# A change to a kernel

A Trainium2 kernel in raw Bass. Each change is traced through the code before it is run; then its result is given, and at the end why.

## The inputs

From the reference program:

~~~python
D_MODEL = 1024
BATCH = 1
SEQ = 256
DEPTH = 4
N_MIXERS = 3
N_MLA = (DEPTH + 2) // 3
N_MOBA = (DEPTH + 1) // 3
N_SSD = DEPTH // 3
NORM_EPS = 1e-6
NEG_INF = -1e30
MAX_POS_OFFSET = 4096
MLA_HEADS = 16
MLA_Q_RANK = 256
MLA_KV_RANK = 256
MLA_NOPE = 128
MLA_ROPE = 64
MLA_V = 128
ROPE_BASE = 10000.0
ATTN_QBLOCK = 128
MOBA_HEADS = 8
MOBA_HEAD_DIM = D_MODEL // MOBA_HEADS
MOBA_BLOCK = 256
MOBA_TOPK = 3
MOBA_QCHUNK = 16
REL_BUCKETS = 32
REL_MAX_DIST = 128
SSD_INNER = 2 * D_MODEL
SSD_HEAD_DIM = 64
SSD_HEADS = SSD_INNER // SSD_HEAD_DIM
SSD_GROUPS = 2
SSD_HEADS_PER_GROUP = SSD_HEADS // SSD_GROUPS
SSD_STATE = 128
SSD_CONV = 4
SSD_CONV_DIM = SSD_INNER + 2 * SSD_GROUPS * SSD_STATE
SSD_IN_DIM = SSD_INNER + SSD_CONV_DIM + SSD_HEADS
SSD_CHUNK = 128
MLP_HIDDEN = 4 * D_MODEL
kernel_name = 'hybrid_mla_moba_ssd_trunk'
~~~

The reference program's inputs, by name, type and shape:

~~~text
x: float32 [1, 256, 1024]
positions: int32 [1, 256]
norm_mix: float32 [4, 1024]
norm_mlp: float32 [4, 1024]
norm_final: float32 [1024]
rel_bias: float32 [32, 8]
mla_w_in: float32 [2, 1024, 576]
mla_q_norm: float32 [2, 256]
mla_w_uq: float32 [2, 256, 3072]
mla_kv_norm: float32 [2, 256]
mla_w_ukv: float32 [2, 256, 4096]
mla_w_o: float32 [2, 2048, 1024]
moba_w_qkv: float32 [1, 1024, 3072]
moba_w_o: float32 [1, 1024, 1024]
ssd_w_in: float32 [1, 1024, 4640]
ssd_conv_w: float32 [1, 4, 2560]
ssd_conv_b: float32 [1, 2560]
ssd_dt_bias: float32 [1, 32]
ssd_a_log: float32 [1, 32]
ssd_d: float32 [1, 32]
ssd_norm: float32 [1, 2048]
ssd_w_out: float32 [1, 2048, 1024]
mlp_w1: float32 [4, 1024, 4096]
mlp_w2: float32 [4, 4096, 1024]
~~~

## The kernel

This version passes the check below. Parts that the changes do not touch are left out, as marked.

~~~python
import math
from contextlib import ExitStack
import numpy as np
import concourse.bass as bass
from concourse import mybir
F32 = mybir.dt.float32
F32R = mybir.dt.float32r
I32 = mybir.dt.int32
ALU = mybir.AluOpType
ACT = mybir.ActivationFunctionType
AX = mybir.AxisListType
P = 128
SEQ = 256
T = SEQ // P
DM = 1024
KD = DM // P
# ... lines 17 to 24 left out
AHEAD = 3
MLA_H, NOPE, ROPE, VD, QR, KVR = 16, 128, 64, 128, 256, 256
MLA_GRP = 4
MLA_SCALE = (NOPE + ROPE) ** -0.5
MOBA_H, MOBA_D = 8, 128
MOBA_SCALE = MOBA_D ** -0.5
BUCKETS, MAX_DIST = 32, 128
SSD_IN, SSD_HD, SSD_H, SSD_G, SSD_N, SSD_CONV = 2048, 64, 32, 2, 128, 4
# ... lines 33 to 51 left out
        half = BUCKETS // 2
# ... lines 53 to 58 left out
class Jobs:
    def __init__(self, bank_ready, bank_free):
        self.bank_ready, self.bank_free = bank_ready, bank_free
        self.at = {}
# ... lines 63 to 65 left out
    def add(self, key, bank=None, ready=None, freed=None):
        b = (self.last + 1) % 4 if bank is None else bank
        self.last = b
        if ready is None:
            self.n_ready[b] += 1
            ready = (self.bank_ready[b], self.n_ready[b])
        if freed is None:
            self.n_free[b] += 1
            freed = (self.bank_free[b], self.n_free[b])
        assert key not in self.at, key
        self.at[key] = (b, ready, freed, self.prev_freed[b])
        self.prev_freed[b] = freed
def build(nc, A, out, stages):
    ctx = ExitStack()
    with ctx:
        def sb(name, shape, dt=F32, c=ctx):
            return c.enter_context(nc.sbuf_tensor(name, shape, dt))
        def sem(name):
            return ctx.enter_context(nc.semaphore(name))
# ... lines 85 to 90 left out
        xn = sb("xn", [P, T, DM])
# ... lines 92 to 94 left out
        ident = sb("ident", [P, P])
        mask = sb("mask", [P, 384])
        junk = sb("junk", [P, DM])
# ... lines 98 to 100 left out
        neghalf = sb("neghalf", [P, 4])
        acc = [[ctx.enter_context(nc.psum_tensor(f"acc{t}{h}", [P, 512], F32)) for h in range(2)] for t in range(T)]
        bank = [ctx.enter_context(nc.psum_tensor(f"bank{b}", [P, 512], F32)) for b in range(4)]
        raw_loaded = [sem(f"raw_loaded{s}") for s in range(SLOTS)]
        w_hi_done = [sem(f"w_hi_done{s}") for s in range(SLOTS)]
        w_split = [sem(f"w_split{s}") for s in range(SLOTS)]
        w_used = [sem(f"w_used{s}") for s in range(SLOTS)]
        bank_ready = [sem(f"bank_ready{b}") for b in range(4)]
        bank_free = [sem(f"bank_free{b}") for b in range(4)]
        ident_loaded = sem("ident_loaded")
        mask_loaded = sem("mask_loaded")
        x_loaded = [sem(f"x_loaded{t}") for t in range(T)]
        x_ready = sem("x_ready")
        gain_loaded = sem("gain_loaded")
        ssq_done = sem("ssq_done")
        ms_done = sem("ms_done")
        rstd_done = sem("rstd_done")
        xn_done = sem("xn_done")
        pool_const = sem("pool_const")
        h_hi_done = sem("h_hi_done")
        acc_done = sem("acc_done")
        relu_done = sem("relu_done")
        usq_done = sem("usq_done")
        uhi_done = sem("uhi_done")
        ulo_done = sem("ulo_done")
        out_stored = sem("out_stored")
        dve_seq = sem("dve_seq")
# ... lines 128 to 137 left out
        drow = sb("drow", [ZT, 2])
        drows = sb("drows", [ZT, 2, SSD_HD])
        scol = sb("scol", [P, P + ZT])
# ... lines 141 to 147 stand in the diff
        with ExitStack() as stage:
            relu = sb("relu", [P, 2, 512], F32, stage)
            rsq = sb("rsq", [P, 2, 512], F32, stage)
            uhi = sb("uhi", [P, 2, 2, SEQ], F32R, stage)
            ulo = sb("ulo", [P, 2, 2, SEQ], F32R, stage)
        cn = xn[:, :, 0:QR + KVR]
        ropa, ropb, qp = (xn[:, :, n:n + 256].rearrange("p t (h d) -> p t h d", h=MLA_GRP) for n in (512, 768, 0))
        with ExitStack() as stage:
# ... lines 156 to 173 left out
                invf = sb("invf", [P, ROPE // 2], F32, mla)
                ang = sb("ang", [P, 4, T, ROPE // 2], F32, mla)
            bias = sb("bias", [P, MOBA_H, 384], F32, stage)
# ... lines 177 to 208 stand in the diff
        mla_sems = {L: {n: sem(f"{n}_{L}") for n in
                        ("c_ssq_done", "c_ms_done", "c_rstd_done", "cn_done", "c_hi_done", "kp_done", "q_roped")}
                    for kind, L, i in stages if kind == "mla"}
        rope_loaded = sem("rope_loaded")
        qkvg_loaded = sem("qkvg_loaded")
        ang_done = sem("ang_done")
        sin_done = sem("sin_done")
        bias_dram = nc.dram_tensor("bias_rows", (MOBA_H, P, 384), F32, kind="Internal").ap()
        rel_loaded = sem("rel_loaded")
        brow_stored = sem("brow_stored")
        bias_loaded = sem("bias_loaded")
        units, first = [], {}
        def unit(key, a, b, *srcs):
            first[key] = len(units)
            units.append((a, b, srcs))
        def rows(w, lo, hi):
            return w[lo:hi, :].rearrange("(k p) n -> p k n", p=P)
        def cols(w, lo, hi):
            return w[:, lo:hi].rearrange("(k p) n -> p k n", p=P)
        def used(key):
            return w_used[first[key] % SLOTS], first[key] // SLOTS + 1
        jobs = Jobs(bank_ready, bank_free)
# ... lines 231 to 243 left out
        def plan_attn(L, heads, piece, w_o):
            for h in range(heads + 1):
# ... lines 246 to 250 left out
                if 1 <= h <= heads:
                    jobs.add(("O", L, h - 1))
                last = heads // 2 - 1
# ... lines 254 to 260 stand in the diff
                     cols(A["mla_w_uq"][i], MLA_GRP * (NOPE + ROPE) * g, MLA_GRP * (NOPE + ROPE) * (g + 1)))
                jobs.add(("qpe", L, g))
            if q == 1:
                jobs.add(("qn", L, g, 0))
                jobs.add(("qn", L, g, 1), ready=used(("uq", L, g)))
# ... lines 266 to 301 left out
            plan_attn(L, MOBA_H, lambda h: plan_moba_piece(L, h + 1) if h < MOBA_H - 1 else None, A["moba_w_o"][0])
        def plan_ssd(L):
            w = A["ssd_w_in"][0]
# ... lines 305 to 341 stand in the diff
        stage_unit = {}
        for j, (kind, L, i) in enumerate(stages):
# ... lines 344 to 354 left out
        for j, (kind, L, i) in enumerate(stages):
# ... lines 356 to 368 left out
        def open_job(te, key):
            b, _, _, before = jobs.at[key]
            if before:
                te.wait_ge(*before)
            return bank[b]
        def job_ready(eng, key):
            eng.wait_ge(*jobs.at[key][1])
            return bank[jobs.at[key][0]]
        def ready(key):
            return jobs.at[key][1][0]
        def freed(key):
            return jobs.at[key][2][0]
        def job_copied(eng, key):
            eng.wait_ge(*jobs.at[key][2])
        split_to = {"act": 0, "dve": 0}
        def act_splits(act, key, ahead=AHEAD):
            while split_to["act"] < min(first.get(key, key) + ahead + 1, len(units)):
                n = split_to["act"]
                s, k = n % SLOTS, n // SLOTS
                e = units[n][0] * units[n][1]
                act.wait_ge(raw_loaded[s], raw_count[n])
                if k:
                    act.wait_ge(w_used[s], k)
                nc.scalar.activation(whi[:, s, :e], raw[:, s, :e], ACT.Copy).then_inc(w_hi_done[s], 1)
                split_to["act"] += 1
        def dve_splits(dve, key, ahead=AHEAD):
            while split_to["dve"] < min(first.get(key, key) + ahead + 1, len(units)):
                n = split_to["dve"]
                s, k = n % SLOTS, n // SLOTS
                e = units[n][0] * units[n][1]
                dve.wait_ge(w_hi_done[s], k + 1)
                nc.vector.tensor_tensor(wlo[:, s, :e], raw[:, s, :e], whi[:, s, :e].bitcast(F32),
                                        ALU.subtract).then_inc(w_split[s], 1)
                split_to["dve"] += 1
        dve_count = [0]
        def link(dve, ins):
            dve_count[0] += 1
            ins.then_inc(dve_seq, 1)
            dve.wait_ge(dve_seq, dve_count[0])
# ... lines 408 to 413 left out
        def tok(t):
            return slice(t * P, (t + 1) * P)
# ... lines 416 to 510 left out
        def pe_tr(te, j, t, halves=(0, 1)):
# ... lines 512 to 518 left out
        def tile_ready(te, j, t, halves=(0, 1)):
# ... lines 520 to 529 left out
        def pe_channels(te, ps, key, width, parts=None):
# ... lines 531 to 576 left out
        def pe_out(te, key, lhs, first_unit, last_unit, tiles=range(T)):
# ... lines 578 to 584 left out
        def pe_out_last(te, keys, lhs, lhs_ready, j, begun=False):
# ... lines 586 to 628 left out
        acc_rounds, rounds = {}, 0
        for j, (kind, L, i) in enumerate(stages):
# ... lines 631 to 679 left out
        for kind, L, i in stages:
# ... lines 681 to 887 left out
        def pe_mla(te, j, L):
# ... lines 889 to 934 left out
            def qk_waits(h):
                g, hh = h // 4, h % 4
# ... lines 937 to 963 left out
        def dve_mla(dve, j, L, i):
# ... lines 965 to 981 left out
            for t in range(T):
                src = ps[:, t * ROPE:(t + 1) * ROPE].unsqueeze(1)
# ... lines 984 to 1021 left out
        def act_moba_piece(act, L, h):
# ... lines 1023 to 1032 left out
            nc.scalar.activation(kT[:, h % 2, 0, :], ps[:, SEQ:2 * SEQ], ACT.Copy).then_inc(freed(key), 1)
# ... lines 1034 to 1052 left out
        def pe_bias(te):
# ... lines 1054 to 1056 left out
            nc.tensor.matmul(ps[0:MOBA_H, 0:384], relx[:], onehot[:], start=True, stop=True).then_inc(ready("bias"), 1)
        def dve_bias(dve):
            ps = job_ready(dve, "bias")
            nc.vector.tensor_copy(biasrow[:], ps[0:MOBA_H, 0:384]).then_inc(freed("bias"), 1)
        def pool_bias_store(pool):
            job_copied(pool, "bias")
            pool.dma_start(bias_dram, biasrow[:].unsqueeze(1).to_broadcast([MOBA_H, P, 384])).then_inc(brow_stored, 16)
        def pool_bias_load(pool, j):
            pool.wait_ge(brow_stored, 16)
            wait_x(pool, j, T - 1)
            for dst, off, n in ((bias[:, :, P:3 * P], P - 1, 2 * P), (bias[:, :, 0:P], 2 * P - 1, P)):
# ... lines 1068 to 1073 stand in the diff
                pe_channels(te, open_job(te, key), key, units[first[key]][1])
            pe_first_channels(te, j, ["dt", ("cv", 0)])
            te.wait_ge(ssd_loaded, 96)
            te.wait_ge(drows_done, 1)
            ps = open_job(te, "scol")
# ... lines 1079 to 1093 stand in the diff
                    te.wait_ge(silu_done, 2)
                    ps = open_job(te, "cb")
                    for g in range(SSD_G):
                        for c in range(T):
                            i = g * T + c
# ... lines 1099 to 1157 stand in the diff
                    te.wait_ge(glo_done, n + 1)
# ... lines 1159 to 1165 stand in the diff
            v = dtv[0:SSD_H]
            act_splits(act, "dt")
            act.wait_ge(ssd_loaded, 96)
            nc.scalar.activation(headc[:, 2:3], headc[:, 1:2], ACT.Exp).then_inc(da_done, 1)
            act.wait_ge(dt_abs, 1)
            nc.scalar.activation(v[:, EXP, :], v[:, U, :], ACT.Exp, scale=-1.0).then_inc(dt_exp, 1)
            act.wait_ge(dt_u, 1)
            nc.scalar.activation(v[:, LN, :], v[:, U, :], ACT.Ln).then_inc(dt_ln, 1)
            ps = job_ready(act, "scol")
            nc.scalar.activation(scol[:, 0:116], ps[:, 0:116], ACT.Copy)
# ... lines 1176 to 1184 stand in the diff
                s = n % 2
                if n >= 2:
                    act.wait_ge(silu_done, n - 1)
                nc.scalar.activation(cvin[:, s, :, SSD_CONV - 1:], ps[:].rearrange("p (i n) -> p i n", i=2), ACT.Copy)
                for i in range(2):
                    tile = 16 + 2 * n + i if n < 2 else 2 * (n - 2) + i
                    ins = nc.scalar.activation(cacc[:, s, i, :], ps[:, i * SEQ:(i + 1) * SEQ], ACT.Identity,
                                               bias=scol[:, 80 + tile:81 + tile], scale=scol[:, 60 + tile:61 + tile])
# ... lines 1193 to 1220 stand in the diff
                for i in range(2):
# ... lines 1222 to 1256 stand in the diff
            nc.vector.tensor_copy(drows[:], drow[:].unsqueeze(2).to_broadcast([ZT, 2, SSD_HD])).then_inc(drows_done, 1)
            nc.vector.memset(cvin[:, :, :, 0:SSD_CONV - 1], 0.0)
            dve_splits(dve, "dt")
            ps = job_ready(dve, "dt")
            nc.vector.tensor_scalar(v[:, DT, :], ps[0:SSD_H, 0:SEQ], headc[:, 0:1], None, ALU.add).then_inc(freed("dt"), 1)
# ... lines 1262 to 1272 left out
            link(dve, nc.vector.tensor_tensor(v[:, LN, :], v[:, LN, :], v[:, DEC, :], ALU.add))
            link(dve, nc.vector.tensor_tensor(v[:, LN, :], v[:, LN, :], v[:, DD, :], ALU.mult))
            link(dve, nc.vector.tensor_tensor(v[:, LN, :], v[:, LN, :], v[:, EXP, :], ALU.mult))
            nc.vector.scalar_tensor_tensor(out=v[:, DTO, :], in0=v[:, DT, :], scalar=0.0, in1=v[:, LN, :], op0=ALU.max,
# ... lines 1277 to 1287 stand in the diff
                s = n % 2
                for tap in range(SSD_CONV - 2, -1, -1):
                    for i in range(2):
                        tile = 16 + 2 * n + i if n < 2 else 2 * (n - 2) + i
                        ins = nc.vector.scalar_tensor_tensor(out=cacc[:, s, i, :], in0=cvin[:, s, i, tap:tap + SEQ],
                                                             scalar=scol[:, 20 * tap + tile:20 * tap + tile + 1],
                                                             in1=cacc[:, s, i, :], op0=ALU.mult, op1=ALU.add)
                    if tap:
                        link(dve, ins)
                ins.then_inc(conv_done, 1)
            def diffs(q):
# ... lines 1299 to 1328 stand in the diff
                    tile = 2 * n + i
# ... lines 1330 to 1337 stand in the diff
                dve.wait_ge(ghi_done, n + 1)
                for i in range(2):
                    ins = nc.vector.scalar_tensor_tensor(out=glo[:, n % 2, i, :], in0=gy[:, n % 2, i, :],
                                                         scalar=scol[:, 100 + 2 * n + i:101 + 2 * n + i],
                                                         in1=ghi[:, n % 2, i, :].bitcast(F32), op0=ALU.mult,
                                                         op1=ALU.subtract)
                ins.then_inc(glo_done, 1)
            def mean_square(g):
# ... lines 1346 to 1447 stand in the diff
            for t in range(T):
                ins = nc.vector.tensor_scalar(ang[:, 0, t, :], invf[:], pos_f[:, t:t + 1], None, ALU.mult)
            link(dve, ins)
# ... lines 1451 to 1461 left out
        def act_angles(act):
            act.wait_ge(ang_done, 1)
            nc.scalar.activation(csn[:, :, 1, 0, :], ang[:, 2], ACT.Sin, scale=-1.0).then_inc(sin_done, 1)
# ... lines 1465 to 1469 left out
        def _(sp):
            def gains(j):
# ... lines 1472 to 1475 left out
                if j == NN - 1:
                    src = A["norm_final"].unsqueeze(0)
                else:
                    kind, L, _ = stages[j]
                    src = A["norm_mlp" if kind == "mlp" else "norm_mix"][L:L + 1, :]
                sp.dma_start(gbc[:], src.to_broadcast([P, DM])).then_inc(gain_loaded, 16)
            sp.dma_start(x[:, 0, :], A["x"][0, tok(0), :]).then_inc(x_loaded[0], 16)
# ... lines 1483 to 1485 left out
            for n, (a, b, srcs) in enumerate(units):
# ... lines 1487 to 1494 left out
                for i, src in enumerate(srcs):
                    dst = raw[:, s, :a * b].rearrange("p (a b) -> p a b", a=a)[:, :, i * w:(i + 1) * w]
# ... lines 1497 to 1561 left out
        def _(dve):
            if "moba" in kinds and not bias_in_mla:
                dve_bias(dve)
            for j in range(NN):
# ... lines 1566 to 1570 left out
                kind, L, i = stages[j]
# ... lines 1572 to 1610 left out
~~~

## The check

Each version is built for the chip and then run in the instruction-level simulator with its race detector on. The run must end, and the outputs must be finite and agree with the reference within bounds. A version can fail by a data race, a semaphore race, a deadlock, NaN or inf, wrong values, a read of memory that it has not written, or a refusal by the build. The simulator fills memory that was never written with NaN and refuses most reads of bytes that still belong to an earlier tile.

## Change 1, to the kernel above

~~~diff
--- before.py
+++ after.py
@@ -141,7 +141,7 @@
         upper = sb("upper", [P, P])
         ones = sb("ones", [P, 1])
         headc = sb("headc", [SSD_H, 4])
-        tokv = sb("tokv", [P, 6, SSD_H])
+        tokv = sb("tokv", [P, 5, SSD_H])
         g_ms = sb("g_ms", [P, SSD_G, T])
         g_rstd = sb("g_rstd", [P, SSD_G, T])
         kp = sb("kp", [P, T, 4, ROPE])
@@ -177,32 +177,32 @@
         dtv = xn[:].rearrange("p t (a n) -> p (t a) n", n=SEQ)
         xdt = xn[:, 0, :].rearrange("p (c n) -> p c n", c=T)
         dxdt = xn[:, 1, 0:512]
-        prevT = xn[:, 1, 512:1024]
-        y_sb = junk[:].rearrange("p (c n) -> p c n", c=T)
+        cross = junk[:].rearrange("p (h n) -> p h n", h=8)
         with ExitStack() as stage:
             xsT = sb("xsT", [P, ZT, SEQ], F32, stage)
             BT = sb("BT", [P, SSD_G, SEQ], F32, stage)
             CT = sb("CT", [P, SSD_G, SEQ], F32, stage)
-            Btok = sb("Btok", [P, SSD_G, P], F32, stage)
+            cbx = sb("cbx", [P, SSD_G, P], F32, stage)
             cbm = sb("cbm", [P, SSD_G, T, P], F32, stage)
             dec = sb("dec", [P, 4, 8, P], F32, stage)
             with ExitStack() as conv_stage:
                 cvin = sb("cvin", [P, 2, 2, SEQ + SSD_CONV - 1], F32, conv_stage)
                 cacc = sb("cacc", [P, 2, 2, SEQ], F32, conv_stage)
+            ghi = sb("ghi", [P, 2, 2, SEQ], F32R, stage)
+            glo = sb("glo", [P, 2, 2, SEQ], F32R, stage)
+            gsq = sb("gsq", [P, 512], F32, stage)
+            gss = [xn[:, 1, 512:1024], sb("gss", [P, 512], F32, stage)[:]]
             gy = sb("gy", [P, 2, 2, SEQ], F32, stage)
             sz = sb("sz", [P, 2, 2, SEQ], F32, stage)
-            gsq = sb("gsq", [P, 512], F32, stage)
-            gss = sb("gss", [P, 512], F32, stage)
-            ghi = sb("ghi", [P, 2, 2, SEQ], F32R, stage)
-            glo = sb("glo", [P, 2, 2, SEQ], F32R, stage)
         acs_dram = nc.dram_tensor("acs_rows", (SSD_H, SEQ), F32, kind="Internal").ap()
         if "ssd" in kinds:
             (ssd_loaded, upper_loaded, acs_stored, dt_abs, dt_exp, dt_u, dt_ln, dt_out, da_done, acs_done, dec_io,
              drows_done, conv_done, silu_done, dec_diff, dec_exp, dec_ready, dx_done, g_done, gsq_done, gadd_done,
-             ghi_done, glo_done, gms_done, grstd_done, ssd_half, tokv_done) = (sem(n) for n in (
+             ghi_done, glo_done, gms_done, grstd_done, ssd_half, tokv_done, cross_loaded, cross_exp,
+             cross_ready) = (sem(n) for n in (
                  "ssd_loaded upper_loaded acs_stored dt_abs dt_exp dt_u dt_ln dt_out da_done acs_done dec_io "
                  "drows_done conv_done silu_done dec_diff dec_exp dec_ready dx_done g_done gsq_done gadd_done "
-                 "ghi_done glo_done gms_done grstd_done ssd_half tokv_done").split())
+                 "ghi_done glo_done gms_done grstd_done ssd_half tokv_done cross_loaded cross_exp cross_ready").split())
             dec_loaded = [sem(f"dec_loaded{b}") for b in range(4)]
         at_sems = {L: {n: sem(f"{n}_{L}") for n in ("scores_masked", "exp_done", "probs_normed", "o_hi_done")}
                    for kind, L, i in stages if kind in ("mla", "moba")}
@@ -254,7 +254,7 @@
                 for p in [(h - 4) // 2] if 4 <= h < heads and h % 2 == 0 else [last - 1, last] if h == heads else []:
                     unit(("wo", L, p), 2, DM, rows(w_o, 2 * P * p, 2 * P * (p + 1)))
                 step_unit[L, h] = len(units) - 1
-        out_units = {0: [], 1: [0, 1], 2: [2, 3], 3: [], 4: [4, 5, 6, 7]}
+        out_units = {0: [], 1: [0, 1], 2: [2, 3], 3: [4, 5, 6, 7]}
         def plan_mla_piece(L, i, g, q):
             if q == 0:
                 unit(("uq", L, g), 2, MLA_GRP * (NOPE + ROPE),
@@ -305,37 +305,38 @@
             dt_col = SSD_IN + SSD_XBC
             unit("dt", KD, SSD_H, cols(w, dt_col, dt_col + SSD_H))
             jobs.add("dt", ready=used("dt"))
+            def gate_unit(n, bank=None):
+                unit(("z", n), KD, 256, cols(w, 256 * n, 256 * (n + 1)))
+                jobs.add(("z", n), bank, ready=used(("z", n)))
+            def turned_inputs(q):
+                jobs.add(("xT", q, 0), 2)
+                jobs.add(("xT", q, 1), 3)
             for n in range(10):
                 c = SSD_IN + (SSD_IN + 256 * n if n < 2 else 256 * (n - 2))
                 unit(("cv", n), KD, 256, cols(w, c, c + 256))
-                jobs.add(("cv", n), ready=used(("cv", n)))
+                jobs.add(("cv", n), {8: 1, 9: 2}.get(n), ready=used(("cv", n)))
                 if n == 0:
                     jobs.add("scol")
                 if n == 4:
                     jobs.add("tokv")
                     jobs.add("cb")
-                    jobs.add("Btok")
-            for q in range(5):
-                if q < 4:
-                    jobs.add(("xT", q, 0))
-                    jobs.add(("xT", q, 1))
+                    jobs.add("cbx")
+                if n in (5, 7):
+                    gate_unit((n - 5) // 2)
+                if n == 7:
+                    turned_inputs(0)
+            for q in range(4):
                 if q:
-                    jobs.add(("yT", q - 1, 0))
-                    jobs.add(("yT", q - 1, 1))
-                if q < 4:
-                    for u in range(2):
-                        n = 2 * q + u
-                        unit(("z", n), KD, 256, cols(w, 256 * n, 256 * (n + 1)))
-                        jobs.add(("z", n), ready=used(("z", n)))
-                        if u == 0:
-                            jobs.add(("st", q))
-                    jobs.add(("yd", q, 0))
-                    jobs.add(("yo", q))
-                    jobs.add(("yd", q, 1))
-                if q in (2, 4):
-                    jobs.add(("ss", q // 2 - 1))
+                    gate_unit(2 * q, 2)
+                    gate_unit(2 * q + 1, 3)
+                jobs.add(("y", 2 * q), 0)
+                jobs.add(("y", 2 * q + 1), 1)
+                if q < 3:
+                    turned_inputs(q + 1)
                 for n in out_units[q]:
                     unit(("so", L, n), 2, DM, rows(A["ssd_w_out"][0], 256 * n, 256 * (n + 1)))
+                if q >= 2:
+                    jobs.add(("ss", q - 2), 3)
         bias_in_mla = "moba" in kinds and kinds[0] == "mla"
         if "moba" in kinds and not bias_in_mla:
             jobs.add("bias")
@@ -1068,6 +1069,11 @@
                 src = bass.AP(bias_dram.tensor, off, [[383, P], [P * 384, MOBA_H], [1, n]])
                 pool.dma_start(dst, src).then_inc(bias_loaded, 16)
         DT, EXP, U, LN, DD, DEC, DTO, ACS = range(8)
+        so_of = {L: {n: ("so", L, n) for n in range(8)} for kind, L, i in stages if kind == "ssd"}
+        split_early, split_late = {}, {}
+        for so in so_of.values():
+            split_early = {1: so[1], 2: ("z", 5), 3: ("z", 7)}
+            split_late = {1: ("z", 5), 2: so[3], 3: so[5]}
         def pe_ssd(te, j, L):
             def proj(key):
                 wait_unit(te, key)
@@ -1079,15 +1085,47 @@
             nc.tensor.transpose(ps[:, 0:116], crows[0:116, :], ident[0:116, 0:116])
             nc.tensor.transpose(ps[:, P:P + ZT], drows[:].rearrange("p a b -> p (a b)"),
                                 ident[0:ZT, 0:ZT]).then_inc(ready("scol"), 1)
+            def scan(n):
+                q = n // 2
+                ps = open_job(te, ("y", n))
+                for i in range(2):
+                    hh = [4 * (n % 2) + 2 * i + a for a in range(2)]
+                    ch = [slice(h * SSD_HD, (h + 1) * SSD_HD) for h in hh]
+                    dst = [ps[a * SSD_HD:(a + 1) * SSD_HD, i * SEQ:(i + 1) * SEQ] for a in range(2)]
+                    for a in range(2):
+                        nc.tensor.matmul(dst[a][:, tok(0)], xdt[:, 0, ch[a]], dec[:, (2 * q) % 4, hh[a], :],
+                                         start=True, stop=True)
+                    for a in range(2):
+                        nc.tensor.matmul(dst[a][:, tok(1)], xdt[:, 1, ch[a]], dec[:, (2 * q + 1) % 4, hh[a], :],
+                                         start=True, stop=False)
+                    for a in range(2):
+                        mm = nc.tensor.matmul(dst[a][:, tok(1)], dxdt[:, ch[a]], cross[:, hh[a], :],
+                                              start=False, stop=True)
+                mm.then_inc(ready(("y", n)), 1)
+            def turn_inputs(q):
+                te.wait_ge(silu_done, 2 + 2 * q + 2)
+                for c in range(T):
+                    ps = open_job(te, ("xT", q, c))
+                    for i in range(4):
+                        mm = nc.tensor.transpose(ps[:, i * P:(i + 1) * P], xsT[:, 4 * q + i, tok(c)], ident[:])
+                    mm.then_inc(ready(("xT", q, c)), 1)
+            def sums(g):
+                te.wait_ge(gadd_done, 3 * (g + 1))
+                ps = open_job(te, ("ss", g))
+                for t in range(T):
+                    for i in range(2):
+                        mm = nc.tensor.matmul(ps[:, t:t + 1], gss[g][:, i * SEQ + t * P:i * SEQ + (t + 1) * P],
+                                              ones[:, 0:1], start=i == 0, stop=i == 1)
+                mm.then_inc(ready(("ss", g)), 1)
             for n in range(10):
                 if n:
                     proj(("cv", n))
                 if n == 4:
                     te.wait_ge(dt_out, 1)
                     te.wait_ge(acs_done, 1)
-                    te.wait_ge(dec_io, 2)
+                    te.wait_ge(dec_io, 1)
                     ps = open_job(te, "tokv")
-                    for i, (row, c) in enumerate(((DTO, 0), (DTO, 1), (ACS, 0), (ACS, 1), (DEC, 0), (DEC, 1))):
+                    for i, (row, c) in enumerate(((DTO, 0), (DTO, 1), (ACS, 0), (ACS, 1), (DEC, 0))):
                         mm = nc.tensor.transpose(ps[:, i * SSD_H:(i + 1) * SSD_H], dtv[0:SSD_H, row, tok(c)],
                                                  ident[0:SSD_H, 0:SSD_H])
                     mm.then_inc(ready("tokv"), 1)
@@ -1099,59 +1137,28 @@
                             mm = nc.tensor.matmul(ps[:, i * P:(i + 1) * P], BT[:, g, tok(c)], CT[:, g, tok(c)],
                                                   start=True, stop=True)
                     mm.then_inc(ready("cb"), 1)
-                    ps = open_job(te, "Btok")
+                    ps = open_job(te, "cbx")
                     for g in range(SSD_G):
-                        mm = nc.tensor.transpose(ps[:, g * P:(g + 1) * P], BT[:, g, tok(0)], ident[:])
-                    mm.then_inc(ready("Btok"), 1)
-            job_copied(te, "Btok")
-            def ydiag(q, c):
-                te.wait_ge(dec_ready, 2 * q + c + 1)
-                job_copied(te, ("xT", q, c))
-                ps = open_job(te, ("yd", q, c))
-                for hh in range(8):
-                    mm = nc.tensor.matmul(ps[:, hh * SSD_HD:(hh + 1) * SSD_HD], dec[:, (2 * q + c) % 4, hh, :],
-                                          xdt[:, c, hh * SSD_HD:(hh + 1) * SSD_HD], start=True, stop=True)
-                mm.then_inc(ready(("yd", q, c)), 1)
-            def sums(g):
-                te.wait_ge(gadd_done, 4 * (g + 1))
-                ps = open_job(te, ("ss", g))
-                for t in range(T):
-                    for i in range(2):
-                        mm = nc.tensor.matmul(ps[:, t:t + 1], gss[:, i * SEQ + t * P:i * SEQ + (t + 1) * P],
-                                              ones[:, 0:1], start=i == 0, stop=i == 1)
-                mm.then_inc(ready(("ss", g)), 1)
-            for q in range(5):
-                if q < 4:
-                    te.wait_ge(silu_done, 2 + 2 * q + 2)
-                    for c in range(T):
-                        ps = open_job(te, ("xT", q, c))
-                        for i in range(4):
-                            mm = nc.tensor.transpose(ps[:, i * P:(i + 1) * P], xsT[:, 4 * q + i, tok(c)], ident[:])
-                        mm.then_inc(ready(("xT", q, c)), 1)
+                        mm = nc.tensor.matmul(ps[:, g * P:(g + 1) * P], BT[:, g, tok(0)], CT[:, g, tok(1)],
+                                              start=True, stop=True)
+                    mm.then_inc(ready("cbx"), 1)
+                if n in (5, 7):
+                    proj(("z", (n - 5) // 2))
+                if n == 7:
+                    turn_inputs(0)
+            for q in range(4):
                 if q:
-                    job_copied(te, ("yd", q - 1, 0))
-                    job_copied(te, ("yd", q - 1, 1))
-                    for u in range(2):
-                        ps = open_job(te, ("yT", q - 1, u))
-                        for i in range(2):
-                            for c in range(T):
-                                mm = nc.tensor.transpose(ps[:, i * SEQ + c * P:i * SEQ + (c + 1) * P],
-                                                         y_sb[:, c, (2 * u + i) * P:(2 * u + i + 1) * P], ident[:])
-                        mm.then_inc(ready(("yT", q - 1, u)), 1)
-                if q < 4:
                     proj(("z", 2 * q))
-                    te.wait_ge(dx_done, q + 1)
-                    ps = open_job(te, ("st", q))
-                    nc.tensor.matmul(ps[:], Btok[:, q // 2, :], dxdt, start=True, stop=True).then_inc(ready(("st", q)), 1)
                     proj(("z", 2 * q + 1))
-                    job_copied(te, ("st", q))
-                    ydiag(q, 0)
-                    ps = open_job(te, ("yo", q))
-                    nc.tensor.matmul(ps[:], CT[:, q // 2, tok(1)], prevT, start=True,
-                                     stop=True).then_inc(ready(("yo", q)), 1)
-                    ydiag(q, 1)
-                if q == 2:
-                    sums(0)
+                job_copied(te, ("xT", q, 0))
+                job_copied(te, ("xT", q, 1))
+                te.wait_ge(dx_done, q + 1)
+                te.wait_ge(dec_ready, 2 * (q + 1))
+                te.wait_ge(cross_ready, q + 1)
+                scan(2 * q)
+                scan(2 * q + 1)
+                if q < 3:
+                    turn_inputs(q + 1)
                 for n in out_units[q]:
                     if n >= 6:
                         break
@@ -1159,7 +1166,8 @@
                     if n == 4:
                         te.wait_ge(ssd_half, 2 * T)
                     pe_out(te, ("so", L, n), (ghi[:, n % 2], glo[:, n % 2]), n % 4 == 0, n % 4 == 3)
-            sums(1)
+                if q >= 2:
+                    sums(q - 2)
             pe_out_last(te, [("so", L, n) for n in (6, 7)], [(ghi[:, n % 2], glo[:, n % 2]) for n in (6, 7)],
                         [[(glo_done, n + 1)] for n in (6, 7)], j)
         def act_ssd(act, j, L):
@@ -1176,9 +1184,27 @@
             nc.scalar.activation(scol[:, P:P + ZT], ps[:, P:P + ZT], ACT.Copy).then_inc(freed("scol"), 1)
             job_copied(act, "scol")
             dst = [BT, CT] + [xsT[:, 2 * n:2 * n + 2, :] for n in range(ZT // 2)]
+            def decays(q):
+                for c in range(T):
+                    b = (2 * q + c) % 4
+                    act.wait_ge(dec_diff, 2 * q + c + 1)
+                    for hh in range(8):
+                        ins = nc.scalar.activation(dec[:, b, hh, :], dec[:, b, hh, :], ACT.Exp, scale=-1.0,
+                                                   bias=tokv[:, 2 + c, 8 * q + hh:8 * q + hh + 1])
+                    ins.then_inc(dec_exp, 1)
+            def cross_decay(q):
+                act.wait_ge(cross_loaded, 16 * (q + 1))
+                nc.scalar.activation(cross, cross, ACT.Exp, scale=-1.0).then_inc(cross_exp, 1)
             def silu(n):
                 act.wait_ge(conv_done, n + 1)
                 nc.scalar.activation(dst[n][:] if n < 2 else dst[n], cacc[:, n % 2], ACT.Silu).then_inc(silu_done, 1)
+            def gate_silu(n):
+                act_splits(act, ("z", n), AHEAD if n < 2 else 0)
+                ps = job_ready(act, ("z", n))
+                if n >= 2:
+                    act.wait_ge(g_done, n - 1)
+                nc.scalar.activation(sz[:, n % 2].rearrange("p a b -> p (a b)"), ps[:],
+                                     ACT.Silu).then_inc(freed(("z", n)), 1)
             for n in range(10):
                 act_splits(act, ("cv", n))
                 ps = job_ready(act, ("cv", n))
@@ -1193,28 +1219,26 @@
                 ins.then_inc(freed(("cv", n)), 1)
                 if n == 1:
                     act.wait_ge(acs_done, 1)
-                    for i in range(2):
-                        ins = nc.scalar.activation(v[:, DEC, tok(i)], v[:, ACS, tok(i)], ACT.Exp,
-                                                   bias=v[:, ACS, P - 1:P] if i == 0 else 0.0,
-                                                   scale=-1.0 if i == 0 else 1.0).then_inc(dec_io, 1)
+                    nc.scalar.activation(v[:, DEC, tok(0)], v[:, DEC, tok(0)], ACT.Exp).then_inc(dec_io, 1)
                 if n:
                     silu(n - 1)
                 if n == 4:
-                    ps = job_ready(act, "Btok")
-                    nc.scalar.activation(Btok[:].rearrange("p a b -> p (a b)"), ps[:, 0:SSD_G * P],
-                                         ACT.Copy).then_inc(freed("Btok"), 1)
+                    ps = job_ready(act, "cbx")
+                    nc.scalar.activation(cbx[:].rearrange("p a b -> p (a b)"), ps[:, 0:SSD_G * P],
+                                         ACT.Copy).then_inc(freed("cbx"), 1)
+                if n in (5, 7):
+                    gate_silu((n - 5) // 2)
+                if n == 5:
+                    decays(0)
+                    cross_decay(0)
             silu(9)
             act.wait_ge(silu_done, 10)
-            def decays(q):
-                for c in range(T):
-                    b = (2 * q + c) % 4
-                    act.wait_ge(dec_diff, 2 * q + c + 1)
-                    nc.scalar.activation(dec[:, b], dec[:, b], ACT.Exp).then_inc(dec_exp, 1)
             def gate_square(n):
                 act.wait_ge(g_done, n + 1)
-                if n:
-                    act.wait_ge(gadd_done, n)
-                nc.scalar.activation(gsq[:], gy[:, n % 2].rearrange("p a b -> p (a b)"), ACT.Square).then_inc(gsq_done, 1)
+                if n % 4 > 1:
+                    act.wait_ge(gadd_done, n - 1 - n // 4)
+                nc.scalar.activation(gsq[:] if n % 4 else gss[n // 4], gy[:, n % 2].rearrange("p a b -> p (a b)"),
+                                     ACT.Square).then_inc(gsq_done, 1)
             def gate_hi(n):
                 if n >= 2:
                     act.wait_ge(*used(("so", L, n - 2)))
@@ -1222,35 +1246,19 @@
                     ins = nc.scalar.activation(ghi[:, n % 2, i, :], gy[:, n % 2, i, :], ACT.Copy,
                                                scale=scol[:, 100 + 2 * n + i:101 + 2 * n + i])
                 ins.then_inc(ghi_done, 1)
-            decays(0)
-            for q in range(5):
-                if 0 < q < 4:
-                    for n in (2 * q - 2, 2 * q - 1):
-                        gate_square(n)
-                        gate_hi(n)
-                if q == 4:
-                    gate_square(6)
-                    gate_square(7)
-                    act_splits(act, ("so", L, 4))
-                    gate_hi(6)
-                    gate_hi(7)
+            for q in range(1, 5):
+                for n in (2 * q - 2, 2 * q - 1):
+                    gate_square(n)
+                    gate_hi(n)
                 if q < 4:
-                    for u in range(2):
-                        n = 2 * q + u
-                        act_splits(act, ("z", n), AHEAD - 1)
-                        ps = job_ready(act, ("z", n))
-                        nc.scalar.activation(sz[:, n % 2].rearrange("p a b -> p (a b)"), ps[:],
-                                             ACT.Silu).then_inc(freed(("z", n)), 1)
-                        if u == 0:
-                            ps = job_ready(act, ("st", q))
-                            nc.scalar.activation(prevT, ps[:], ACT.Copy).then_inc(freed(("st", q)), 1)
-                    ps = job_ready(act, ("yd", q, 0))
-                    nc.scalar.activation(y_sb[:, 0, :], ps[:], ACT.Copy).then_inc(freed(("yd", q, 0)), 1)
-                    act_splits(act, ("z", 2 * q + 1))
-                if q < 3:
-                    decays(q + 1)
-                for n in out_units[q]:
-                    act_splits(act, ("so", L, n), AHEAD - 1)
+                    cross_decay(q)
+                    if q < 3:
+                        decays(q + 1)
+                    act_splits(act, split_early[q], 0)
+                    gate_silu(2 * q)
+                    gate_silu(2 * q + 1)
+                    act_splits(act, split_late[q], 0)
+            act_splits(act, ("so", L, 7), AHEAD - 1)
         def dve_ssd(dve, j, L):
             v = dtv[0:SSD_H]
             dve.wait_ge(ssd_loaded, 96)
@@ -1277,11 +1285,13 @@
                                            op1=ALU.add).then_inc(dt_out, 1)
             dve.wait_ge(dt_out, 1)
             dve.wait_ge(da_done, 1)
-            link(dve, nc.vector.tensor_scalar(v[:, DD, :], v[:, DTO, :], headc[:, 2:3], -1.0, ALU.mult, ALU.mult))
+            link(dve, nc.vector.tensor_scalar(v[:, DD, :], v[:, DTO, :], headc[:, 2:3], None, ALU.mult))
             for c in range(T):
                 ins = nc.vector.tensor_tensor_scan(v[:, ACS, tok(c)], ones[0:SSD_H, :].to_broadcast([SSD_H, P]), v[:, DD, tok(c)], 0.0, ALU.mult,
                                                    ALU.add)
-            ins.then_inc(acs_done, 1)
+            link(dve, ins)
+            nc.vector.tensor_scalar(v[:, DEC, tok(0)], v[:, ACS, tok(0)], v[:, ACS, P - 1:P], None,
+                                    ALU.subtract).then_inc(acs_done, 1)
             def conv(n):
                 dve_splits(dve, ("cv", n))
                 job_copied(dve, ("cv", n))
@@ -1299,30 +1309,66 @@
                 for c in range(T):
                     b = (2 * q + c) % 4
                     dve.wait_ge(dec_loaded[b], 16 * (q // 2 + 1))
-                    for hh in range(8):
-                        ins = nc.vector.tensor_scalar(dec[:, b, hh, :], dec[:, b, hh, :],
-                                                      tokv[:, 2 + c, 8 * q + hh:8 * q + hh + 1], 0.0, ALU.subtract,
-                                                      ALU.min)
-                    ins.then_inc(dec_diff, 1)
+                    nc.vector.tensor_tensor(dec[:, b], dec[:, b],
+                                            tokv[:, 2 + c, 8 * q:8 * q + 8].unsqueeze(2).to_broadcast([P, 8, P]),
+                                            ALU.max).then_inc(dec_diff, 1)
             def decay_cb(q, c):
                 b = (2 * q + c) % 4
                 dve.wait_ge(dec_exp, 2 * q + c + 1)
                 nc.vector.tensor_tensor(dec[:, b], dec[:, b], cbm[:, q // 2, c, :].unsqueeze(1).to_broadcast([P, 8, P]),
                                         ALU.mult).then_inc(dec_ready, 1)
+            def cross_cb(q):
+                dve.wait_ge(cross_exp, q + 1)
+                nc.vector.tensor_tensor(cross, cross, cbx[:, q // 2, :].unsqueeze(1).to_broadcast([P, 8, P]),
+                                        ALU.mult).then_inc(cross_ready, 1)
+            def scaled_inputs(q):
+                hs = slice(8 * q, 8 * q + 8)
+                if q:
+                    dve.wait_ge(*jobs.at["y", 2 * q - 1][1])
+                for c in range(T):
+                    ps = job_ready(dve, ("xT", q, c))
+                    nc.vector.tensor_tensor(xdt[:, c, :].rearrange("p (h d) -> p h d", h=8),
+                                            ps[:].rearrange("p (h d) -> p h d", h=8),
+                                            tokv[:, c, hs].unsqueeze(2).to_broadcast([P, 8, SSD_HD]),
+                                            ALU.mult).then_inc(freed(("xT", q, c)), 1)
+                job_copied(dve, ("xT", q, 0))
+                nc.vector.tensor_tensor(dxdt.rearrange("p (h d) -> p h d", h=8),
+                                        xdt[:, 0, :].rearrange("p (h d) -> p h d", h=8),
+                                        tokv[:, 4, hs].unsqueeze(2).to_broadcast([P, 8, SSD_HD]),
+                                        ALU.mult).then_inc(dx_done, 1)
+            def gate_sum(n):
+                g = n // 4
+                if n % 4 == 0:
+                    return
+                dve.wait_ge(gsq_done, n + 1)
+                if n % 4 > 1:
+                    dve.wait_ge(gadd_done, n - 1 - g)
+                nc.vector.tensor_tensor(gss[g], gss[g], gsq[:], ALU.add).then_inc(gadd_done, 1)
             for n in range(10):
                 conv(n)
                 if n == 4:
                     ps = job_ready(dve, "tokv")
                     nc.vector.tensor_copy(tokv[:].rearrange("p a b -> p (a b)"),
-                                          ps[:, 0:6 * SSD_H]).then_inc(freed("tokv"), 1)
+                                          ps[:, 0:5 * SSD_H]).then_inc(freed("tokv"), 1)
                     job_copied(dve, "tokv")
                     dve.wait_ge(upper_loaded, 16)
                     ps = job_ready(dve, "cb")
                     nc.vector.tensor_tensor(cbm[:].rearrange("p g c l -> p (g c) l"), ps[:].rearrange("p (a l) -> p a l", a=4),
                                             upper[:].unsqueeze(1).to_broadcast([P, 4, P]), ALU.mult).then_inc(freed("cb"), 1)
-            job_copied(dve, "cb")
+                if n == 4:
+                    diffs(0)
+                if n in (5, 7):
+                    dve_splits(dve, ("z", (n - 5) // 2))
+                if n == 7:
+                    job_copied(dve, "cb")
+                    job_copied(dve, "cbx")
+                    decay_cb(0, 0)
+                    decay_cb(0, 1)
+                    cross_cb(0)
+                if n == 8:
+                    scaled_inputs(0)
             def gate(n):
-                ps = job_ready(dve, ("yT", n // 2, n % 2))
+                ps = job_ready(dve, ("y", n))
                 if n >= 2:
                     dve.wait_ge(glo_done, n - 1)
                 for i in range(2):
@@ -1330,8 +1376,8 @@
                     ins = nc.vector.scalar_tensor_tensor(out=gy[:, n % 2, i, :], in0=xsT[:, tile, :],
                                                          scalar=scol[:, P + tile:P + tile + 1],
                                                          in1=ps[:, i * SEQ:(i + 1) * SEQ], op0=ALU.mult, op1=ALU.add)
-                ins.then_inc(freed(("yT", n // 2, n % 2)), 1)
-                job_copied(dve, ("yT", n // 2, n % 2))
+                ins.then_inc(freed(("y", n)), 1)
+                job_copied(dve, ("y", n))
                 job_copied(dve, ("z", n))
                 nc.vector.tensor_tensor(gy[:, n % 2], gy[:, n % 2], sz[:, n % 2], ALU.mult).then_inc(g_done, 1)
             def gate_lo(n):
@@ -1346,102 +1392,69 @@
                 ps = job_ready(dve, ("ss", g))
                 nc.vector.tensor_scalar(g_ms[:, g, :], ps[:, 0:T], SSD_G / SSD_IN, EPS, ALU.mult,
                                         ALU.add).then_inc(freed(("ss", g)), 1)
-            for q in range(5):
+            def half_residual():
+                dve.wait_ge(grstd_done, 1)
+                for t in range(T):
+                    if t == 0:
+                        dve.wait_ge(acc_done, acc_rounds[j])
+                    else:
+                        dve.wait_ge(*used(("so", L, 3)))
+                    for half in range(2):
+                        c = slice(512 * half, 512 * half + 512)
+                        nc.vector.scalar_tensor_tensor(out=x[:, t, c], in0=acc[t][half][:],
+                                                       scalar=g_rstd[:, 0, t:t + 1], in1=x[:, t, c], op0=ALU.mult,
+                                                       op1=ALU.add).then_inc(ssd_half, 1)
+            for q in range(1, 5):
                 if q < 4:
-                    hs = slice(8 * q, 8 * q + 8)
-                    if q:
-                        dve.wait_ge(dx_done, q)
-                    for c in range(T):
-                        ps = job_ready(dve, ("xT", q, c))
-                        nc.vector.tensor_tensor(xdt[:, c, :].rearrange("p (h d) -> p h d", h=8),
-                                                ps[:].rearrange("p (h d) -> p h d", h=8),
-                                                tokv[:, c, hs].unsqueeze(2).to_broadcast([P, 8, SSD_HD]),
-                                                ALU.mult).then_inc(freed(("xT", q, c)), 1)
-                if q:
-                    gate(2 * q - 2)
-                    gate(2 * q - 1)
+                    scaled_inputs(q)
+                for n in (2 * q - 2, 2 * q - 1):
+                    gate(n)
+                for n in (2 * q - 2, 2 * q - 1):
+                    gate_sum(n)
+                    gate_lo(n)
                 if q < 4:
-                    job_copied(dve, ("xT", q, 0))
-                    nc.vector.tensor_tensor(dxdt.rearrange("p (h d) -> p h d", h=8),
-                                            xdt[:, 0, :].rearrange("p (h d) -> p h d", h=8),
-                                            tokv[:, 4, hs].unsqueeze(2).to_broadcast([P, 8, SSD_HD]),
-                                            ALU.mult).then_inc(dx_done, 1)
-                if q == 0:
-                    diffs(0)
-                    decay_cb(0, 0)
-                    decay_cb(0, 1)
-                if q == 4:
-                    dve_splits(dve, ("so", L, 4))
-                if q:
-                    gate_lo(2 * q - 2)
-                    gate_lo(2 * q - 1)
-                if q == 3:
-                    dve.wait_ge(grstd_done, 1)
-                    for t in range(T):
-                        if t == 0:
-                            dve.wait_ge(acc_done, acc_rounds[j])
-                        else:
-                            dve.wait_ge(*used(("so", L, 3)))
-                        for half in range(2):
-                            c = slice(512 * half, 512 * half + 512)
-                            nc.vector.scalar_tensor_tensor(out=x[:, t, c], in0=acc[t][half][:],
-                                                           scalar=g_rstd[:, 0, t:t + 1], in1=x[:, t, c], op0=ALU.mult,
-                                                           op1=ALU.add).then_inc(ssd_half, 1)
-                if q < 4:
-                    dve_splits(dve, ("z", 2 * q), AHEAD - 1)
-                    dve_splits(dve, ("z", 2 * q + 1), AHEAD - 1)
                     if q < 3:
                         diffs(q + 1)
-                    ps = job_ready(dve, ("yo", q))
-                    nc.vector.tensor_tensor(y_sb[:, 1, :].rearrange("p (h d) -> p h d", h=8),
-                                            ps[:].rearrange("p (h d) -> p h d", h=8),
-                                            tokv[:, 5, hs].unsqueeze(2).to_broadcast([P, 8, SSD_HD]),
-                                            ALU.mult).then_inc(freed(("yo", q)), 1)
-                    job_copied(dve, ("yo", q))
-                    ps = job_ready(dve, ("yd", q, 1))
-                    nc.vector.tensor_tensor(y_sb[:, 1, :], ps[:], y_sb[:, 1, :], ALU.add).then_inc(freed(("yd", q, 1)), 1)
+                    cross_cb(q)
                     if q < 3:
                         decay_cb(q + 1, 0)
                         decay_cb(q + 1, 1)
-                    dve_splits(dve, ("z", 2 * q + 1))
-                if q == 2:
-                    mean_square(0)
-                if q == 4:
-                    mean_square(1)
-                for n in out_units[q]:
-                    dve_splits(dve, ("so", L, n), AHEAD - 1)
-                if q == 4:
-                    dve.wait_ge(grstd_done, 2)
+                    dve_splits(dve, split_early[q], 0)
+                    if q == 3:
+                        mean_square(0)
+                        half_residual()
+                    dve_splits(dve, split_late[q], 0)
+            dve_splits(dve, ("so", L, 7), 0)
+            mean_square(1)
+            dve_splits(dve, ("so", L, 7), AHEAD - 1)
+            dve.wait_ge(grstd_done, 2)
             dve.wait_ge(ssd_half, 2 * T)
         def pool_ssd(pool, j, L):
             def load(q):
                 for c in range(T):
                     b = (2 * q + c) % 4
                     if q >= 2:
-                        pool.wait_ge(*jobs.at["yd", q - 2, c][1])
+                        pool.wait_ge(*jobs.at["y", 2 * q - 3][1])
                     src = acs_dram[8 * q:8 * q + 8, tok(c)].unsqueeze(0).to_broadcast([P, 8, P])
                     pool.dma_start(dec[:, b], src).then_inc(dec_loaded[b], 16)
+            def load_cross(q):
+                if q:
+                    pool.wait_ge(*jobs.at["y", 2 * q - 1][1])
+                src = acs_dram[8 * q:8 * q + 8, tok(1)].unsqueeze(0).to_broadcast([P, 8, P])
+                pool.dma_start(cross, src).then_inc(cross_loaded, 16)
             pool.wait_ge(acs_done, 1)
             pool.dma_start(acs_dram, dtv[0:SSD_H, ACS, :]).then_inc(acs_stored, 16)
             pool.wait_ge(acs_stored, 16)
             load(0)
+            load_cross(0)
             load(1)
-            for n in range(8):
-                g = n // 4
-                pool.wait_ge(gsq_done, n + 1)
-                if n % 4:
-                    pool.wait_ge(gadd_done, n)
-                    nc.gpsimd.tensor_tensor(gss[:], gss[:], gsq[:], ALU.add).then_inc(gadd_done, 1)
-                else:
-                    if g:
-                        pool.wait_ge(*jobs.at["ss", 0][1])
-                    nc.gpsimd.tensor_copy(gss[:], gsq[:]).then_inc(gadd_done, 1)
-                if n in (1, 3):
-                    load(n // 2 + 2)
-                if n == 7 or n == 3:
-                    pool.wait_ge(*jobs.at["ss", g][2])
-                    pool.wait_ge(gadd_done, n + 1)
-                    nc.gpsimd.tensor_tensor(g_rstd[:, g, :], g_ms[:, g, :], neghalf[:, 0:T], ALU.pow).then_inc(grstd_done, 1)
+            for q in range(1, 4):
+                load_cross(q)
+                if q < 3:
+                    load(q + 1)
+            for g in range(SSD_G):
+                pool.wait_ge(*jobs.at["ss", g][2])
+                nc.gpsimd.tensor_tensor(g_rstd[:, g, :], g_ms[:, g, :], neghalf[:, 0:T], ALU.pow).then_inc(grstd_done, 1)
         def dve_angles(dve):
             dve.wait_ge(rope_loaded, 32)
             link(dve, nc.vector.tensor_copy(pos_f[:], pos_i[:]))
~~~

### Trace

1. The diff in order.
- `tokv` goes from 6 to 5 rows. `prevT` and `y_sb` go; `cross` views `junk` as [P,8,128].
- `cbx` replaces `Btok`. `ghi, glo, gsq, gss, gy, sz` are reordered after `conv_stage`, and `gss[0]` views `xn[:, 1, 512:1024]`.
- New semaphores: `cross_loaded`, `cross_exp`, `cross_ready`.
- `out_units` has four entries. The SSD plan gets jobs `y`, early `z` 0 and 1, and fixed banks.
- `so_of`, `split_early` and `split_late` are new.
- PE gets `scan`, `turn_inputs`, and `sums` with a count of 3 per group.
- ACT gets the bias form of `decays`, `cross_decay`, `gate_silu`, and a new main loop.
- DVE gets a positive ACS, DEC by subtraction, one-instruction `diffs`, `cross_cb`, `scaled_inputs`, `gate_sum`, and a new main loop.
- Pool loses its sums and gains `load_cross`.

2. Memory. Do the early `z` results overwrite live convolution bytes? `cvin` is 2·2·259·4 = 4144 B and `cacc` is 4096 B, 8240 B in all. The overlay begins with `ghi` 4096, `glo` 4096 and `gsq` 2048, which makes 10240 B; `gss[1]` and `gy` follow, then `sz`. `sz` therefore lies above 8240 B, and `gate_silu(0)` at n = 5 does not touch `cvin` or `cacc`. `gsq` reaches the last bytes of `cacc`, but its first write follows `act.wait_ge(silu_done, 10)`. The set of tensors has the same size as before and `tokv` shrinks.

3. Views of `xn`. `dtv` rows 0 to 3 form `xdt`, rows DD and DEC form `dxdt`, and rows DTO and ACS form `gss[0]`. DVE writes `xdt` first in `scaled_inputs(0)` after n = 8, when the `tokv` transposes have finished, because DVE met their ready semaphore. ACT writes `gss[0]` after `g_done` 1, behind y0, `dec_loaded` and `acs_stored`, so the DMA read of ACS is over.

4. Signs. DD is now `DTO * headc[:, 2:3]`, so ACS is a positive S. `diffs` gives max(S_l, S_s), and the exponential takes -max + S_s, which is at most 0. DEC is exp(S_s - S_127) and `cross` is exp(-S_l) for the second chunk. Their product is the decay between chunks. The scan is followed by `link` before its last column serves as the scalar, so that read is not stale.

5. PSUM in `scan`. For i = 0 the order is tok(0) for a = 0 and 1 with start, tok(1) for a = 0 and 1 with start, then both additions. Does a start clear bits that an addition needs? The PSUM page of the Trainium skill states that a first matmul clears the bits of the whole bank on the quadrants written. a = 0 writes partitions 0 to 63 and a = 1 writes 64 to 127, so the start for a = 1 leaves the bits of a = 0 alone. Each addition finds its bits set. The finished tok(0) columns keep their data. Heads 4(n%2)+2i+a match channel tile 2n+i.

6. Bank order. PE runs cv5, z0, cv6, cv7, z1, xT(0,0) in bank 2, xT(0,1) in bank 3, cv8 in bank 1, cv9 in bank 2, y0, y1. The plan adds them in that order. cv9 waits for xT(0,0) to be freed, which `scaled_inputs(0)` does after conv(8), and conv(8) does not need cv9. No cycle arises there.

7. Square sums. `gate_square(0)` writes `gss[0]`; `gate_sum(1)` raises `gadd_done` to 1, and `gate_square(2)` waits for 2-1-0 = 1. n = 3 waits for 2, and `sums(0)` waits for 3. In the second group n = 6 waits for 4, n = 7 for 5, and `sums(1)` for 6. All of these counts are reached.

8. Decay pipeline, start. DVE at n == 4 calls `diffs(0)`, raising `dec_diff` to 2. ACT at n == 5 calls `decays(0)`, which waits for 1 and 2 and raises `dec_exp` to 2, then `cross_decay(0)`. DVE at n == 7 calls `decay_cb(0, 0)` and `decay_cb(0, 1)`, raising `dec_ready` to 2, then `cross_cb(0)`. PE at q = 0 waits for `dx_done` 1, `dec_ready` 2 and `cross_ready` 1, and computes y0 and y1.

9. Decay pipeline, q = 1. Who treats head group 1? The old DVE loop began at q = 0, so its `diffs(q + 1)` covered group 1. The new loop is `for q in range(1, 5):`, and its first call is `diffs(q + 1)` = `diffs(2)`. The added conv-loop lines call only `diffs(0)`. The ACT loop likewise starts at q = 1 with `decays(q + 1)` = `decays(2)`, and its conv loop calls only `decays(0)`. `decay_cb(q + 1, ...)` gives group 2 as well. The remaining printed lines of `conv`, of the cv copies in ACT, and between the hunks contain no call for group 1. The new side of the ACT hunk counts 19 lines, equal to its header, so none is hidden there.

10. The counts. In ACT at q = 1, after `cross_decay(1)`, which needs only y1 and the DMA, `decays(2)` with c = 0 executes `act.wait_ge(dec_diff, 2 * q + c + 1)` with value 5. DVE at q = 1 passes `scaled_inputs(1)`, gates 0 and 1 and their sums, then `diffs(2)`. `load(2)` waits only for y1, so `dec_loaded[0]` reaches 32. `diffs(2)` raises `dec_diff` from 2 to 4. DVE goes on to `cross_cb(1)`, then `decay_cb(2, 0)`, which waits for `dec_exp` 5 while that semaphore holds 2. ACT waits for `dec_diff` 5, which needs DVE to reach q = 2. Each engine waits for the other.

11. Other engines. PE at q = 1 waits for `dec_ready` 4, which stands at 2. Pool's `load_cross(2)` waits for y3, which PE never computes. Nothing else increments `dec_diff` or `dec_exp`, so neither wait can be met.

12. Weighing. The memory overlay, the PSUM groups and the square sums close. The missing group 1 in `diffs`, `decays` and `decay_cb` leaves `dec_diff` at 4 against a wait of 5 on every schedule. The forecast is a hang in the SSD layer at q = 1, before any output is stored.

Verdict before the run: it deadlocks (chance of passing: 3 in 100).

### Result

The version deadlocked.

~~~text
DeadlockException: Deadlock detected!
simulate(): machine quiescent with 22 timeline(s) still parked — deadlock:
  core 0 I-1539: parked on SemWait { wait: SyncWait { sync_type: semaphore, id: 157, ant_name: Some("dec_diff"), wait_mode: sem_ge_imm, wait_value: Some(5), wait_reg: None }, receive_overhead_ns: 8 }
  core 0 I-310: parked on SemWait { wait: SyncWait { sync_type: semaphore, id: 111, ant_name: Some("w_split3"), wait_mode: sem_ge_imm, wait_value: Some(29), wait_reg: None }, receive_overhead_ns: 0 }
  core 0 I-3436: parked on SemWait { wait: SyncWait { sync_type: semaphore, id: 158, ant_name: Some("dec_exp"), wait_mode: sem_ge_imm, wait_value: Some(5), wait_reg: None }, receive_overhead_ns: 7 }
[cut]
~~~

## Trying a fix

Steps 9 and 10 found it: ACT waits for `dec_diff` 5 and DVE for `dec_exp` 5 because head group 1 lost `diffs`, `decays` and `decay_cb`. `w_split3` 29 is likely a consequence; the rest is cut. The repair supplies all three calls before the loops from q = 1.

~~~diff
--- before.py
+++ after.py
@@ -1234,4 +1234,5 @@
             silu(9)
             act.wait_ge(silu_done, 10)
+            decays(1)
             def gate_square(n):
                 act.wait_ge(g_done, n + 1)
@@ -1368,4 +1369,7 @@
                 if n == 8:
                     scaled_inputs(0)
+                    diffs(1)
+            decay_cb(1, 0)
+            decay_cb(1, 1)
             def gate(n):
                 ps = job_ready(dve, ("y", n))
~~~

`load(1)` waits for no result, so `diffs(1)` lifts `dec_diff` to 4, `decays(1)` lifts `dec_exp` to 4, and `decay_cb` lifts `dec_ready` to 4, which PE needs at q = 1. DVE raises `dec_diff` and finishes conv(9) before it waits for ACT, so no new cycle arises. Later groups then count 6 and 8. No memory is added. The remaining risk is a race or wrong values hidden behind the hang, in the overlays or the left-out lines. Chance of passing: 82 in 100.

The patched version passed the check.

The pass confirms that the added calls for group 1 fill the gap, which cures the fault. They are four calls to three helpers, not three calls, since `decay_cb` is called once for each chunk; no run tried a hunk alone, and the patched version was not run on a chip. The forecast says DVE "finishes conv(9) before it waits for ACT". That is false: `job_copied(dve, ("cv", n))` waits for ACT in each `conv`. The copies of `cv` in ACT stand before its `decays(1)`, so that wait closes no cycle with `dec_diff` 3 or 4.

## Why change 1 failed

The deciding rule is the code's own: a counted wait is met only if enough increments precede it, and here each engine's next increment stands behind its own wait. Before the change, the trip at q = 0 of both main loops kept the counts level. A chip would hang too: the Trainium skill's page "Debugging Trainium Hangs" names unsatisfiable semaphore waits as a cause.

The trace in hindsight. Steps 9 and 10 decided it, and they hold. The failing run confirmed the two values waited for; the held values, 4 for `dec_diff` and 2 for `dec_exp`, come from the code.

Step 7 is false for the failing version where it says "All of these counts are reached". `gate_sum(0)` returns at once and only `gate_sum(1)` adds, so `gadd_done` stops at 1. The waits for 2 to 6 belong to a schedule that gets past q = 1, which the patched version has.

The overlay and PSUM findings of steps 2 and 5 were only partly tested by a run that hung at q = 1, since its outputs were never compared; the bank order of step 6 had been passed up to y1 by then. The pass of the patched version, which keeps those lines, supports them.

To carry over. When the first trips of a software-pipelined loop are moved into a prologue, list for each helper every index it is called with on each engine, and compare the cumulative semaphore counts with the waits inside the loop, from the first one on.
